# A change to a kernel

A Trainium2 kernel in raw Bass. Each change is traced through the code before it is run; then its result is given, and at the end why.

## The inputs

From the reference program:

~~~python
D_MODEL = 2048
BATCH = 1
SEQ = 512
DEPTH = 1
DEC_BATCH = 1
DEC_SEQ = 32
PAST_LEN = 128
CHUNK = 64
LEFT_CHUNKS = 8
WINDOW = LEFT_CHUNKS * CHUNK
BAND = (LEFT_CHUNKS + 1) * CHUNK
HEAD_DIM = 128
D_A = D_MODEL // 2
N_HEADS_A = D_A // HEAD_DIM
D_M = D_MODEL // 4
N_HEADS_M = D_M // HEAD_DIM
N_MEM = 256
D_RNN = D_MODEL // 4
N_RNN_BLOCKS = 8
RNN_BLOCK = D_RNN // N_RNN_BLOCKS
CONV_B = 4
LRU_C = 8.0
D_FF = 3 * D_MODEL
CONV_F = 3
REL_CLIP = 256
EPS = 1e-6
D_MIX = D_A + D_M + D_RNN
D_IN = 3 * D_A + D_M + 2 * D_RNN
SPLITS = (D_A, 2 * D_A, 3 * D_A, 3 * D_A + D_M, 3 * D_A + D_M + D_RNN)
NEG = -1e30
kernel_name = 'hybrid_stream_chunk_encoder'
~~~

The reference program's inputs, by name, type and shape:

~~~text
x_prompt: float32 [1, 512, 2048]
x_sample: float32 [1, 32, 2048]
cache_a_k: float32 [1, 1, 128, 8, 128]
cache_a_v: float32 [1, 1, 128, 8, 128]
cache_mem_k: float32 [1, 1, 256, 4, 128]
cache_mem_v: float32 [1, 1, 256, 4, 128]
cache_b_conv: float32 [1, 1, 3, 512]
state_b_h: float32 [1, 1, 512]
cache_f_conv: float32 [1, 1, 2, 12288]
mem_prompt: float32 [1, 256, 2048]
g_attn: float32 [1, 2048]
w_in: float32 [1, 2048, 4608]
g_q_a: float32 [1, 128]
g_k_a: float32 [1, 128]
rel_table: float32 [1, 8, 513]
g_q_m: float32 [1, 128]
g_k_m: float32 [1, 128]
g_mem: float32 [1, 2048]
w_mem_kv: float32 [1, 2048, 1024]
conv_b_w: float32 [1, 4, 512]
conv_b_b: float32 [1, 512]
w_rg_a: float32 [1, 8, 64, 64]
b_rg_a: float32 [1, 512]
w_rg_i: float32 [1, 8, 64, 64]
b_rg_i: float32 [1, 512]
lru_lambda: float32 [1, 512]
w_out: float32 [1, 2048, 2048]
g_ffn: float32 [1, 2048]
w_up: float32 [1, 2048, 12288]
conv_f_w: float32 [1, 3, 12288]
conv_f_b: float32 [1, 12288]
w_down: float32 [1, 6144, 2048]
~~~

## The kernel

This version passes the check below. Parts that the changes do not touch are left out, as marked.

~~~python
from contextlib import ExitStack
import concourse.bass as bass
from concourse import mybir
ALU = mybir.AluOpType
ACT = mybir.ActivationFunctionType
F32 = mybir.dt.float32
F32R = mybir.dt.float32r
P = 128
D = 2048
KT = D // P
SEQ, DEC = 512, 32
ROWS = SEQ + DEC
HALF = ROWS // 2
BODY = SEQ - HALF
N_MEM = 256
HA, HM = 8, 4
D_A, D_M, D_RNN = HA * P, HM * P, 512
RT = D_RNN // P
PAST = 128
D_FF = 6144
FT = D_FF // P
CB, CF = 4, 3
K8 = KT // 2
PROD = 7
CHUNKS = 4
K6 = FT // CHUNKS // 2
PAIRS_D = KT // 2
# ... lines 28 to 32 left out
CHUNK = 64
REL = 256
Q_TILES = SEQ // P
# ... lines 36 to 38 left out
U_MEM = 0
U_QX = U_MEM + 2 * HM
U_HEAD = U_QX + 2 * HM
# ... lines 42 to 48 stand in the diff
                  ("g_q_m", 1), ("g_k_m", 1), ("conv_b_w", CB * RT), ("conv_b_b", RT),
                  ("b_rg_a", RT), ("b_rg_i", RT), ("lam", RT), ("h0", RT),
                  ("past_b", (CB - 1) * RT), ("conv_f_w", CF * 2 * FT), ("conv_f_b", 2 * FT),
# ... lines 52 to 55 left out
N_MEMROWS = 0
N_MEMK = 1
N_XROWS = N_MEMK + HM
# ... lines 59 to 84 left out
        for n, step in enumerate(steps):
            table[step] = PROD * c + n
    return table
def encoder(nc, xT, memT, cache_kT, cache_v, cache_mkT, cache_mv, params, rel_table, w_in,
            w_mem_kv, w_rg_a, w_rg_i, w_out, w_up, w_down,
            yT, kT_out, vT_out, mkT_out, mvT_out, b_conv_out, b_h_out, f_conv_out):
    with ExitStack() as ctx:
        def sb(name, shape, dt=F32):
            return ctx.enter_context(nc.sbuf_tensor(name, shape, dt))
        def sem(name):
            return ctx.enter_context(nc.semaphore(name))
# ... lines 96 to 101 left out
        rows = sb("rows", [P, KT, ROWS])
        x_at = here()
        xh = sb("xh", [P, KT, ROWS], F32R)
        xl = sb("xl", [P, KT, ROWS], F32R)
        raw_at = here()
        raw = sb("raw", [P, 2, 16 * P])
        wh_at = here()
        wh = sb("wh", [P, 2, 16 * P], F32R)
        wl_at = here()
# ... lines 111 to 115 left out
        mean_rows = sb("mean_rows", [P, P])
        f_last = sb("f_last", [P, 2 * FT, 4])
        overlay = nc.sbuf_base
        def place(cursor, name, shape, dt=F32):
            size = 4
            for n in shape[1:]:
                size *= n
            t = nc.alloc_sbuf_tensor_at(name, shape, dt, offset=overlay + cursor[0])
            cursor[0] += -(-size // 32) * 32
            return t
        at_a = [0]
# ... lines 127 to 129 left out
        behind_z = list(at_a)
        sq_high = place(at_a, "sq_high", [P, 2, HALF], F32R)
        sq_low = place(at_a, "sq_low", [P, 2, HALF], F32R)
        sq, sd = place(behind_z, "sq", [P, 2, HALF]), place(behind_z, "sd", [P, 2, HALF])
# ... lines 134 to 146 stand in the diff
        scale_q = place(at_a, "scale_q", [P, 2])
        lam = place(at_a, "lam", [P, 7, RT])
        row_max = place(at_a, "row_max", [P, TILES])
        row_neg = place(at_a, "row_neg", [P, TILES])
# ... lines 151 to 155 left out
        def over(name, shape, offset, dt=F32):
            return nc.alloc_sbuf_tensor_at(name, shape, dt, offset=offset)
# ... lines 158 to 189 left out
        pair1_d = over("pair1_d", [P, 4, K6 * P], rows_at)
        stage = [over("stage0", [P, 2, ROWS], rows_at + 16 * K6 * P),
                 over("stage1", [P, 2, ROWS], x_at + 5 * slot_size)]
        y_rest = over("y_rest", [P, 2, ROWS], u_at + slot_size)
# ... lines 194 to 205 stand in the diff
        means = slots[3]
        ext_dram = nc.dram_tensor("bias_by_distance", [HA, EXT], F32, kind="Internal")
# ... lines 208 to 210 left out
        raw_loaded = [sem("raw_loaded0"), sem("raw_loaded1")]
        hi_split = sem("hi_split")
        lo_split = sem("lo_split")
        tile_ready = sem("tile_ready")
        tile_read = sem("tile_read")
        xhi = sem("xhi")
        xlo = sem("xlo")
        rows_used = sem("rows_used")
        params_in = sem("params_in")
        conv_f_in = sem("conv_f_in")
        mem_in = [sem(f"mem_in{n}") for n in range(4)]
        x_in = [sem(f"x_in{n}") for n in range(4)]
# ... lines 223 to 231 left out
        gates_in = sem("gates_in")
        consts = sem("consts")
        set_apart = sem("set_apart")
# ... lines 235 to 241 stand in the diff
        lam_exp = sem("lam_exp")
        squares = sem("squares")
        squares_low = sem("squares_low")
        means_ready = sem("means_ready")
# ... lines 246 to 317 left out
        def col(name, n=0):
            if isinstance(n, int):
                return par[:, PAR[name] + n:PAR[name] + n + 1]
            return par[:, bass.ds(n + PAR[name], 1)]
        def halves(ap):
            return ap.rearrange("p (c n) -> p c n", c=2)
        def k_major(w):
            return w.rearrange("(k p) n -> p k n", p=P)
# ... lines 326 to 335 left out
        def mem_bank(t):
            return slots[t % 2][:, t // 2 % 2, 0:N_MEM]
        def mem_vT(n):
            return vT[:, n % 2 * N_MEM:(n % 2 + 1) * N_MEM]
# ... lines 340 to 347 stand in the diff
            if g < FT:
                return quarter[g % 2][:, q, :]
# ... lines 350 to 356 left out
        def tiles_of(d):
            p = d % PAIRS_D
            first = p if p < 4 else p + 4
            return first, first + 4
        def two_tiles(d):
            first, second = tiles_of(d)
# ... lines 363 to 376 left out
        class Chain:
            def __init__(self, engine, semaphore):
                self.engine, self.semaphore, self.n, self.more = engine, semaphore, 0, 0
            def link(self, instruction):
                self.n += 1
                instruction.then_inc(self.semaphore, 1)
                self.engine.wait_ge(self.semaphore, self.n + self.more)
            def enter(self, i, per):
                self.at, self.per, self.more = self.n, per, per * i
            def leave(self, rounds):
                assert self.n - self.at == self.per, (self.n - self.at, self.per)
                self.n, self.more = self.n + self.per * (rounds - 1), 0
        block = ctx.enter_context(nc.Block())
# ... lines 390 to 403 stand in the diff
                n = keys.shape[1] // P
                sp.dma_start(past[:, a % 2, 0:n, :].rearrange("p c n -> p (c n)"),
                             keys).then_inc(past_in[a % 2], 16)
# ... lines 407 to 413 stand in the diff
                          cache_mv.rearrange("(c p) h d -> h p c d", p=P)[m])
            def head_loads(h, hr, flips=0, logits=0):
# ... lines 416 to 433 left out
            def store_k(h, hr, more=0):
                sp.wait_ge(normed, N_HEAD + 2 * h + 2 + 2 * more)
                apart(sp, more)
                store(kT_out, hr, kT[:, :], k_out)
            def store_v(h, hr, more=0):
                sp.wait_ge(tile_read, U_HEAD + PER_H * (h + 1) + PER_H * more)
                apart(sp, more)
# ... lines 441 to 466 stand in the diff
                    half = slice(CHUNK * b, CHUNK * (b + 1))
                    sp.dma_start(rg[half, g, :, half],
                                 w.rearrange("(t b) i j -> b i t j", b=2)[b]).then_inc(gates_in, 16)
            sp.dma_start(par[:, n_early:], params[:, n_early:]).then_inc(conv_f_in, 16)
            def store_mem_k(n):
                sp.wait_ge(normed, N_MEMK + n + 1)
                sp.dma_start(mkT_out[n], memk[:, n, :]).then_inc(mk_out, 16)
            def store_mem_v(n):
                sp.wait_ge(tile_read, HM + n + 1)
# ... lines 476 to 519 left out
            load(U_OUT, out_w(0))
            load(U_OUT + 1, out_w(1))
            load(U_OUT + 2, out_w(2))
            sp.wait_ge(mixed, RT)
# ... lines 524 to 531 stand in the diff
            def spill(k):
                sp.wait_ge(tile_read, U_OUT + k + 1)
                if k >= 4:
                    sp.wait_ge(spilled[k % 4], 16 * (k // 4))
                sp.dma_start(k_major(yT)[:, k, :], rows[:, k, :]).then_inc(spilled[k % 4], 16)
            def load_quarter(i, q):
                first = i * P + q // 2 * D_FF
                sp.dma_start(quarter[i % 2][:, q, :].rearrange("p (k n) -> p k n", k=K8),
                             k_major(w_up)[:, q % 2 * K8:(q % 2 + 1) * K8, first:first + P]
                             ).then_inc(quarter_in[i % 2][q], 16)
# ... lines 542 to 552 stand in the diff
                spill(k)
            sp.wait_ge(t_lo, 4)
# ... lines 555 to 600 left out
            for g in range(CELLS - 1):
                first = PROD * ((g - FT + PAIRS_D) // PAIRS_D)
# ... lines 603 to 677 left out
        def _(pool):
            chain = Chain(pool, pool_step)
            nc.gpsimd.memset(mean_rows[:], 1.0 / D).then_inc(consts, 1)
            nc.gpsimd.memset(z[:, 0, 0:P], 1.0 / P).then_inc(consts, 1)
            nc.gpsimd.memset(eps[:], EPS).then_inc(consts, 1)
            nc.gpsimd.memset(zero[:], 0.0).then_inc(consts, 1)
            chain.link(nc.gpsimd.memset(ident[:], 0.0))
# ... lines 685 to 722 stand in the diff
                nc.gpsimd.memset(bias[0:CHUNK, h % 2, SEQ - CHUNK:SEQ], MASKED).then_inc(bias_masked, 1)
            mask(0)
# ... lines 725 to 727 left out
            mask(HA - 1)
            pool.wait_ge(flip_read, flips_before(HM + HA))
# ... lines 730 to 736 stand in the diff
                tile = rows[:, k, :]
                if k:
# ... lines 739 to 742 left out
                if k:
                    nc.gpsimd.tensor_tensor(sum1[:], sum1[:], sq1[:], ALU.add).then_inc(sums_x1, 1)
# ... lines 745 to 776 left out
            def add_to_y(i):
# ... lines 778 to 787 left out
                nc.gpsimd.dma_start(two_tiles(d), stage[d % 2][:], accum_op=ALU.add).then_inc(y_out[d % 2], 16)
# ... lines 789 to 797 left out
                    make_t(FT - 1)
            add_to_y(CELLS - 2)
# ... lines 800 to 810 stand in the diff
                    ready(k)
                    src, dst = rows[:, k, first:end], xh[:, k, first:end]
                    if gain is None:
                        nc.scalar.copy(dst, src).then_inc(xhi, 1)
                    else:
                        nc.scalar.mul(dst, src, col(gain, k)).then_inc(xhi, 1)
                    if between and k == at:
                        between()
            def square(n, u, more=0, tiles=0, width=ROWS):
                act.wait_ge(tile_read, u + 1 + tiles)
                act.wait_ge(means_ready, n + more)
                src, dst = (z[:], sq_high[:]) if width == ROWS else \
                    (z[:, 0, 0:width], sq[:, 0, 0:width])
                nc.scalar.activation(dst, src, ACT.Square).then_inc(squares, 1)
            def root(n, more=0, width=ROWS, out=sd):
                act.wait_ge(means_ready, n + 1 + more)
                if n > 0:
                    act.wait_ge(normed, n + more)
                if width == ROWS:
                    dst, src = out[:], means[:, :, 0:HALF]
                else:
                    dst, src = out[:, 0, 0:width], means[:, 0, 0:width]
                nc.scalar.activation(dst, src, ACT.Sqrt, bias=eps[:]).then_inc(roots_ready, 1)
            def exps(a, t, more=0):
                act.wait_ge(logits_ready, TILES * a + t + 1 + TILES * more)
                n, w = (P if t < Q_TILES else DEC), keys(a, t)
                nc.scalar.activation(prob[t][0:n, 0:w], prob[t][0:n, 0:w], ACT.Exp,
                                     bias=row_neg[0:n, t:t + 1],
                                     accum_out=row_sum[0:n, t:t + 1]).then_inc(exps_ready, 1)
            def read_prob(a, t, more=0):
# ... lines 841 to 843 left out
                if t < Q_TILES:
                    n = keys(a, t)
                    nc.scalar.copy(probT[:, at:at + n], flip[:, 0:n]).then_inc(flip_read, 1)
                elif a < HM:
                    nc.scalar.copy(probT[:, at:at + 2 * DEC], flip[:, 0:2 * DEC]).then_inc(flip_read, 1)
                else:
                    chain.link(nc.scalar.copy(probT[:, at:at + DEC], flip[:, 0:DEC]))
                    nc.scalar.copy(probT[0:DEC, at + DEC:at + 2 * DEC],
                                   flip[0:DEC, DEC:2 * DEC]).then_inc(flip_read, 1)
            def read_v(h, s, more=0):
# ... lines 854 to 857 left out
                else:
                    nc.scalar.copy(v_rows[0:DEC, Q_TILES, :], flip[0:DEC, 0:P]).then_inc(flip_read, 1)
# ... lines 860 to 885 left out
            def recurrence(j, beat, last=False):
                if (beat == 2) != last:
                    return
                if beat == 0:
# ... lines 890 to 894 left out
                    nc.scalar.activation(xc[:, SEQ:ROWS], xb[:, at:at + DEC], ACT.Identity,
                                         bias=b, scale=w).then_inc(b_tap, 1)
                if beat in (2, 3):
                    n = beat - 2
                    act.wait_ge(gate_ready, 2 * j + n + 1)
                    nc.scalar.activation(halves((ga, gi)[n]), means[:, :, 0:HALF], ACT.Sigmoid,
                                         bias=col(("b_rg_a", "b_rg_i")[n], j)).then_inc(gate_open, 1)
# ... lines 902 to 907 left out
                if beat == 5:
                    act.wait_ge(ratio_ready, j + 1)
                    nc.scalar.activation(tan, tan, ACT.Sqrt, bias=zero[:]).then_inc(scale_ready, 1)
            def head_norm(beat, h, q_or_k, i=0):
# ... lines 912 to 914 left out
                else:
                    root(n, 4 * i)
            chain = Chain(act, act_step)
            act.wait_ge(consts, 6)
# ... lines 919 to 961 stand in the diff
                if m >= 1:
                    hi(u + 1)
# ... lines 964 to 1017 left out
            def gelu_gate(j):
                act.wait_ge(tile_read, U_GB + j + 1)
# ... lines 1020 to 1024 left out
                if beat in (7, 11):
                    gelu_gate(beat // 4 - 1)
            hi(U_OUT)
# ... lines 1028 to 1034 stand in the diff
                    gelu_gate(3)
                if k >= HA + HM:
                    act.wait_ge(mixed, k - HA - HM + 1)
            split_rows(None, 0, ROWS, o_ready, 11, lambda: hi(U_OUT + 1))
            def hi_x1(k):
                f, n = form_of(k)
                act.wait_ge(tile_read, U_OUT + k + 1)
                if f:
                    nc.scalar.mul(bh[:, 2, n, :], rows[:, k, HALF:ROWS], col("g_ffn", k)).then_inc(b22_hi, 1)
# ... lines 1044 to 1047 left out
                nc.scalar.mul(bh[:, f, n, :], rows[:, k, 0:HALF], col("g_ffn", k)).then_inc(x1_hi, 1)
            def scale_x1(k):
# ... lines 1050 to 1052 left out
                nc.scalar.mul(rows[:, k, :], rows[:, k, :], col("g_ffn", k)).then_inc(x1_scaled, 1)
            def hi_t(dst, src):
                nc.scalar.copy(dst, src).then_inc(t_hi, 1)
            def hi_op(p, i):
                n = at(p, i)
                if n < 2:
                    act.wait_ge(tile_ready, U_END - 1)
                elif n == 2:
                    act.wait_ge(rows_used, X1_UPPER)
# ... lines 1062 to 1074 left out
            def keep_a(i):
# ... lines 1076 to 1078 left out
                if i == 0:
                    act.wait_ge(tile_ready, U_END)
# ... lines 1081 to 1219 left out
        @block.vector
        def _(dve):
# ... lines 1222 to 1230 stand in the diff
                for k in tiles:
                    dve.wait_ge(xhi, count + k + 1)
                    src, high, dst = (t[:, k, first:end] for t in (rows, xh, xl))
                    if gain is None:
                        ins = nc.vector.tensor_tensor(dst, src, high.bitcast(F32), ALU.subtract)
                    else:
                        ins = nc.vector.scalar_tensor_tensor(dst, src, col(gain, k), high.bitcast(F32),
                                                             ALU.mult, ALU.subtract)
                    ins.then_inc(xlo, 1)
                    if between and k == at:
                        between()
# ... lines 1242 to 1245 left out
            def read_z(u, n, more=0, norms=0, width=ROWS):
                dve.wait_ge(normed, n + norms)
                dve.wait_ge(tile_ready, u + 1 + more)
# ... lines 1249 to 1252 left out
                nc.vector.tensor_tensor(dst, src, r, ALU.mult).then_inc(tile_read, 1)
            def read_v(u, v, more=0, more_v=0, width=ROWS):
# ... lines 1255 to 1265 left out
                dve.wait_ge(tile_ready, u + 1 + more)
# ... lines 1267 to 1270 left out
                nc.vector.tensor_tensor(dst, src, r, ALU.mult).then_inc(tile_read, 1)
# ... lines 1272 to 1280 left out
            def square_low(u, count, more=0, norms=0):
                dve.wait_ge(tile_read, u + 1 + more)
# ... lines 1283 to 1322 left out
            def recurrence(j, beat):
                def tap(k):
                    return col("conv_b_w", k * RT + j)
                if beat == 0:
# ... lines 1327 to 1334 left out
                    nc.vector.tensor_tensor(xb[:, at:at + DEC], src[:, 1, BODY:HALF],
                                            rstd[:, 1, BODY:HALF], ALU.mult).then_inc(tile_read, 1)
                    dve.wait_ge(tile_read, u + 1)
# ... lines 1338 to 1342 left out
                if beat == 1:
                    dve.wait_ge(b_tap, j + 1)
                    dve.wait_ge(xb_ready, j + 1)
                    for k in range(CB - 2, -1, -1):
# ... lines 1347 to 1349 left out
                        ins = nc.vector.scalar_tensor_tensor(xc[:, SEQ:ROWS], xb[:, at:at + DEC],
# ... lines 1351 to 1353 left out
                    ins.then_inc(conv_ready, 1)
# ... lines 1355 to 1372 left out
            dve.wait_ge(consts, 6)
# ... lines 1374 to 1377 left out
            link(v.tensor_scalar(L[2], raw_lam, -1.0, None, ALU.mult))
            link(v.tensor_tensor(L[0], L[2], raw_lam, ALU.max))
            v.tensor_scalar(L[2], L[2], 0.0, None, ALU.max)
# ... lines 1381 to 1389 stand in the diff
            link(v.tensor_tensor(L[4], L[1], L[3], ALU.mult))
            link(v.tensor_tensor(L[5], L[4], L[4], ALU.mult))
            link(v.tensor_scalar(L[3], L[5], 1.0 / 15, 1.0 / 13, ALU.mult, ALU.add))
# ... lines 1393 to 1399 left out
            dve.wait_ge(table_in, 16)
            flat = Q_TILES * P - 1 - REL
# ... lines 1402 to 1424 stand in the diff
                    for beat in range(4):
                        recurrence(m - 1, beat)
                        if beat == 0:
                            lo(u + 1)
# ... lines 1429 to 1473 left out
            def read_g(j):
                if j == 0:
                    dve.wait_ge(normed, N_X1ROWS)
                dve.wait_ge(tile_ready, U_GB + j + 1)
                v.tensor_tensor(z[:], psum(U_GB + j), rstd[:], ALU.mult
                                ).then_inc(tile_read, 1)
# ... lines 1480 to 1494 left out
            lo(U_OUT)
            read_g(2)
            mix_g(2)
# ... lines 1498 to 1505 stand in the diff
                if isinstance(mm, int):
                    x = halves(rows[:, mm, :])
                else:
                    x = rows[:, bass.ds(mm, 1), :].rearrange("p o (c n) -> p (o c) n", c=2)
                v.tensor_tensor(x, psum(t), x, ALU.add).then_inc(tile_read, 1)
# ... lines 1511 to 1787 left out
        def _(pe):
            mm = nc.tensor.matmul
            def products(out, weights, high, low, first, last):
                w_high, w_low = weights
                for c, (dst, hs, ls) in enumerate(zip(out, high, low)):
                    mm(dst, w_high, hs, start=first, stop=False)
                    mm(dst, w_high, ls, start=False, stop=False)
# ... lines 1795 to 1813 stand in the diff
                        pe.wait_ge(xlo, first + k + 1)
                    ins = products(out, [x[:, k, :] for x in w], [xh[:, k, a:b] for a, b in n],
                                   [xl[:, k, a:b] for a, b in n], k == 0, k == KT - 1)
                    if k == KT // 2 - 1 and stage_ends:
                        ins.then_inc(rows_used, 1)
                    if k == KT - 1:
                        ins.then_inc(tile_ready, 1)
                    if k % 4 == 3:
                        between(k // 4)
            def mean(n, matrix, square, more=0, width=ROWS):
                if n > 0:
                    pe.wait_ge(roots_ready, n + more)
                if width < ROWS:
                    mm(means[:, 0, 0:width], matrix, square[:, 0:width],
                       start=True, stop=True).then_inc(means_ready, 1)
                    return
                for c in range(2):
                    ins = mm(means[:, c, 0:HALF], matrix, square[:, c * HALF:(c + 1) * HALF],
                             start=True, stop=True)
                ins.then_inc(means_ready, 1)
# ... lines 1834 to 1838 left out
            def head_mean(n, count, more=0):
                pe.wait_ge(squares_low, count + more)
                pe.wait_ge(roots_ready, n + more)
                for c in range(2):
                    mm(means[:, c, 0:HALF], mean_head[:], sq_high[:, c, :], start=True, stop=False)
                    ins = mm(means[:, c, 0:HALF], mean_head[:], sq_low[:, c, :], start=False, stop=True)
                ins.then_inc(means_ready, 1)
            def score(a, t, more=0):
# ... lines 1847 to 1856 left out
                if t < Q_TILES:
                    key = memk[:, a, :] if a < HM else kT[:, 0:keys(a, t)]
                    ins = mm(scores[:, 0:keys(a, t)], q[:, t * P:(t + 1) * P], key, start=True, stop=True)
                elif a < HM:
                    ins = mm(scores[0:DEC, 0:N_MEM], q[:, SEQ:ROWS], cached, start=True, stop=True)
                else:
                    mm(scores[0:DEC, 0:PAST], q[:, SEQ:ROWS], cached[:, 0:PAST], start=True, stop=True)
                    ins = mm(scores[0:DEC, PAST:PAST + DEC], q[:, SEQ:ROWS], kT[:, SEQ:ROWS],
# ... lines 1865 to 1872 left out
            def flip_prob(a, t, more=0):
# ... lines 1874 to 1884 left out
                ins.then_inc(flip_ready, 1)
            def flip_memory(m):
                pe.wait_ge(tile_read, HM + m + 1)
                flip_free(m)
                for c in range(2):
                    ins = turn(flip[:, c * P:(c + 1) * P], mem_vT(m)[:, c * P:(c + 1) * P])
                ins.then_inc(flip_ready, 1)
            def flip_v(h, s, more=0):
                pe.wait_ge(tile_read, U_HEAD + PER_H * (h + 1) + PER_H * more)
                flip_free(flips_before(HM + h) + s, PER_A * more)
                if s == 0:
                    for t in range(Q_TILES):
                        ins = turn(flip[:, t * P:(t + 1) * P], vT[:, t * P:(t + 1) * P])
                else:
                    ins = turn(flip[0:DEC, 0:P], vT[:, SEQ:ROWS])
                ins.then_inc(flip_ready, 1)
            def output(a, s, more=0):
                flip_free(flips_before(a + 1) - 2 + s, PER_A * more)
                if s == 0:
                    for t in range(Q_TILES):
                        n = keys(a, t) // P
                        for c in range(n):
                            value = memv[:, a, c, :] if a < HM else v_rows[:, c, :]
                            at = probT_at(a, t) + c * P
                            ins = mm(flip[:, t * P:(t + 1) * P], value, probT[:, at:at + P],
                                     start=c == 0, stop=c == n - 1)
                else:
                    at = probT_at(a, Q_TILES)
                    mm(flip[:, 0:DEC], past[:, a % 2, 2, :], probT[:, at:at + DEC], start=True, stop=False)
                    if a < HM:
                        ins = mm(flip[:, 0:DEC], past[:, a % 2, 3, :], probT[:, at + DEC:at + 2 * DEC],
                                 start=False, stop=True)
                    else:
                        ins = mm(flip[:, 0:DEC], v_rows[0:DEC, Q_TILES, :],
                                 probT[0:DEC, at + DEC:at + 2 * DEC], start=False, stop=True)
                ins.then_inc(flip_ready, 1)
# ... lines 1921 to 1927 left out
            def band_head(h, beat, i=0):
# ... lines 1929 to 1933 left out
                if 3 <= beat < 3 + TILES:
                    flip_prob(a, beat - 3, more)
# ... lines 1936 to 1941 stand in the diff
                    pe.wait_ge(gate_open, 2 * j + n)
                for c in range(2):
                    ins = mm(means[:, c, 0:HALF], rg[:, n, j, :], xc[:, c * HALF:(c + 1) * HALF],
                             start=True, stop=True)
                ins.then_inc(gate_ready, 1)
            pe.wait_ge(consts, 6)
            def mem_between(u):
# ... lines 1949 to 1955 stand in the diff
                        if what == "k":
                            mem_mean(m)
                        else:
# ... lines 1959 to 1967 stand in the diff
                    if m == 0:
                        if beat == 2:
# ... lines 1970 to 1976 stand in the diff
                    memory_head(m - 1, beat)
                    if beat in (2, 3):
                        gate(m - 1, beat - 2)
                def x_b_between(beat, m=m):
                    if beat == (1 if m else 2):
                        if m:
                            pe.wait_ge(gate_open, 2 * m)
# ... lines 1984 to 1990 stand in the diff
                    b = 4 * n + beat
                    if h == 0:
                        if b == 0:
                            output(HM - 2, 1)
                        if b < 8:
                            memory_head(HM - 1, b)
                        if b == 8:
                            output(HM - 1, 1)
                        if b in (2, 3):
                            gate(HM - 1, b - 2)
                    if b in (5, 9):
                        if h == 0:
                            pe.wait_ge(gate_open, 2 * RT)
                        qk = b // 4 - 1
                        head_mean(N_HEAD + 2 * h + qk, HM + 2 * h + qk + 1, 4 * i)
                    if h >= 1:
                        band_head(h - 1, b, i)
# ... lines 2008 to 2014 left out
                        head_unit(h, n, i)
            for j in range(RT):
# ... lines 2017 to 2023 stand in the diff
                if i == 0:
                    ready, count = {1: (x1_lo, K8), 2: (x1_lo, KT), 5: (t_lo, 1), 6: (t_lo, 3),
                                    7: (t_lo, 4), 4: (t_lo, 5), 3: (b22_lo, 1)}[p]
                    pe.wait_ge(ready, count)
# ... lines 2028 to 2031 left out
                if p in (1, 2) and i == 0:
                    pe.wait_ge(tile_read, U_END - 2 + p)
# ... lines 2034 to 2044 left out
                tiles = width(i) // P
                for k in range(tiles):
# ... lines 2047 to 2049 left out
                    ins = mm(out, w_low, high[:, k, :], start=False, stop=k == tiles - 1, skip_group_check=True)
                ins.then_inc(product, 1)
# ... lines 2052 to 2085 left out
    parts = [tiles(a["g_attn"][0]), tiles(a["g_mem"][0]), tiles(a["g_ffn"][0]),
             tiles(a["g_q_a"][0]), tiles(a["g_k_a"][0]), tiles(a["g_q_m"][0]), tiles(a["g_k_m"][0]),
             tiles(a["conv_b_w"][0]), tiles(a["conv_b_b"][0]), tiles(a["b_rg_a"][0]),
             tiles(a["b_rg_i"][0]), tiles(a["lru_lambda"][0]), tiles(a["state_b_h"][0, 0]),
             past(a["cache_b_conv"][0, 0]), tiles(a["conv_f_w"][0]), tiles(a["conv_f_b"][0]),
             past(a["cache_f_conv"][0, 0])]
# ... lines 2092 to 2128 left out
~~~

## The check

Each version is built for the chip and then run in the instruction-level simulator with its race detector on. The run must end, and the outputs must be finite and agree with the reference within bounds. A version can fail by a data race, a semaphore race, a deadlock, NaN or inf, wrong values, a read of memory that it has not written, or a refusal by the build. The simulator fills memory that was never written with NaN and refuses most reads of bytes that still belong to an earlier tile.

## Change 1, to the kernel above

~~~diff
--- before.py
+++ after.py
@@ -42,7 +42,7 @@
 U_GB = U_HEAD + 3 * HA
 U_OUT = U_GB + RT
 U_END = U_OUT + KT
-X1_UPPER = 3
+X1_UPPER = 2
 PAR = {}
 _n = 0
 for _name, _w in (("g_attn", KT), ("g_mem", KT), ("g_ffn", KT), ("g_q_a", 1), ("g_k_a", 1),
@@ -134,13 +134,15 @@
         vT = place(at_a, "vT", [P, ROWS])
         memk = place(at_a, "memk", [P, HM, N_MEM])
         memv = place(at_a, "memv", [P, HM, 2, P])
+        probT = place(at_a, "probT", [P, 10 * P + 2 * DEC])
+        mem_x_at = overlay + at_a[0]
         qT = place(at_a, "qT", [P, ROWS])
         kT = place(at_a, "kT", [P, ROWS])
         v_rows = place(at_a, "v_rows", [P, TILES, P])
         prob = [place(at_a, f"prob{t}", [P, max(t + 1, 2) * P]) for t in range(Q_TILES)]
         prob.append(place(at_a, "prob_s", [P, N_MEM]))
-        probT = place(at_a, "probT", [P, 10 * P + 2 * DEC])
         bias = place(at_a, "bias", [P, 2, SEQ])
+        assert overlay + at_a[0] >= mem_x_at + 4 * KT * N_MEM
         past = place(at_a, "past", [P, 2, 4, P])
         rg = place(at_a, "rg", [P, 2, RT, P])
         xb = place(at_a, "xb", [P, ROWS + 2 * (CB - 1)])
@@ -194,12 +196,14 @@
         assert u_at + slot_size + 8 * ROWS <= rows_at + KT * ROWS * 4 and 5 * slot_size + 8 * ROWS <= 8 * form
         xc, ga, gi, dec, tan = (rows[:, n, :] for n in range(5))
         q_m = [rows[:, 5, :], rows[:, 6, :]]
-        sum0, sq0 = qT[:, :], kT[:, :]
-        mem_squares = [t[:, c, 0:N_MEM] for t in (z, sq, sd) for c in range(2)]
-        mem_squares += [vT[:, 0:N_MEM], vT[:, N_MEM:2 * N_MEM]]
-        x_squares = [bias[:].rearrange("p c n -> p (c n)"), past[:].rearrange("p a c n -> p (a c n)"),
-                   v_rows[:].rearrange("p t n -> p (t n)"), xb[:, CB - 1:]]
-        x_squares = [t[:, 0:ROWS] for t in x_squares]
+        mem_x = over("mem_x", [P, KT, N_MEM], mem_x_at)
+        mem_sq = over("mem_sq", [P, KT, N_MEM], wl_at)
+        mem_sum = z[:, 1, 0:N_MEM]
+        mem_w = [over(f"mem_w{n}", [P, 16 * P], a + 64 * P * half) for n, (a, half) in
+                 enumerate(((wh_at, 0), (wh_at, 1), (raw_at, 0), (raw_at, 1),
+                            (wh_at, 0), (wh_at, 1), (wl_at, 0), (wl_at, 1)))]
+        x_sum = past[:].rearrange("p a c n -> p (a c n)")[:, 0:ROWS]
+        x_sq = [xb[:, CB - 1:CB - 1 + ROWS], rg[:].rearrange("p g t n -> p (g t n)")[:, 0:ROWS]]
         spread, table = probT[0:HA, 0:EXT], probT[0:HA, EXT:EXT + 2 * REL + 1]
         slots = [ctx.enter_context(nc.psum_tensor(f"out{n}", [P, 2, 512], F32)) for n in range(4)]
         scores, flip = slots[2][:, 0, :], slots[2][:, 1, :]
@@ -235,7 +239,11 @@
         pool_step = sem("pool_step")
         dve_step = sem("dve_step")
         act_step = sem("act_step")
-        row_squares = sem("row_squares")
+        mem_w_in = [sem(f"mem_w_in{n}") for n in range(U_QX)]
+        mem_squared = sem("mem_squared")
+        mem_scaled = sem("mem_scaled")
+        x_squared = sem("x_squared")
+        x_summed = sem("x_summed")
         sums_ready = sem("sums_ready")
         prepared = sem("prepared")
         lam_ready = sem("lam_ready")
@@ -340,8 +348,8 @@
         def mem_steps(u):
             return {3: [("k", 0)], 4: [("k", 1)], 5: [("k", 2)], 6: [("k", 3), ("v", 0)],
                     7: [("v", 1), ("v", 2)]}.get(u, [])
-        def x_early(u):
-            return {6: range(0, 6), 7: range(6, KT)}.get(u, range(0))
+        def x_tiles(u):
+            return range(4 * (u - 3), 4 * (u - 2)) if u < U_QX - 1 else range(0)
         def form_of(k):
             return k // K8, k % K8
         def quarter_of(g, q):
@@ -390,14 +398,24 @@
         @block.sync
         def _(sp):
             def load(u, src, more=0):
-                if u >= 2:
-                    sp.wait_ge(hi_split, u - 1 + more)
-                    sp.wait_ge(lo_split, u - 1 + more)
+                if u < U_QX + 2:
+                    sp.wait_ge(tile_ready, u - 5)
+                else:
+                    sp.wait_ge(hi_split, u - U_QX - 1 + more)
+                    sp.wait_ge(lo_split, u - U_QX - 1 + more)
                     apart(sp, more)
                 sp.dma_start(raw[:, u % 2, :].rearrange("p (k n) -> p k n", k=src.shape[1]),
                              src).then_inc(raw_loaded[u % 2], 16)
-            def mem_w(c):
-                return k_major(w_mem_kv)[:, :, c * P:(c + 1) * P]
+            def load_mem_w(u):
+                if u in (4, 5):
+                    sp.wait_ge(tile_ready, u - 3)
+                if u in (6, 7):
+                    sp.wait_ge(sums_ready, 1)
+                sp.dma_start(mem_w[u][:].rearrange("p (k n) -> p k n", k=KT),
+                             k_major(w_mem_kv)[:, :, u * P:(u + 1) * P]).then_inc(mem_w_in[u], 16)
+            def load_x(n):
+                sp.dma_start(rows[:, 4 * n:4 * n + 4, :],
+                             k_major(xT)[:, 4 * n:4 * n + 4, :]).then_inc(x_in[n], 16)
             def in_w(c):
                 return k_major(w_in)[:, :, bass.ds(c, P)]
             def load_past(a, keys, values):
@@ -407,7 +425,7 @@
                 sp.dma_start(past[:, a % 2, 2:2 + n, :], values).then_inc(past_in[a % 2], 16)
             def m_past(m):
                 if m == 0:
-                    sp.wait_ge(sums_ready, 2)
+                    sp.wait_ge(means_ready, N_XROWS + 1)
                 if m >= 2:
                     sp.wait_ge(flip_ready, flips_before(m - 1))
                 load_past(m, cache_mkT[m],
@@ -441,26 +459,25 @@
                 store(vT_out, hr, vT[:, :], v_out)
             n_early = PAR["conv_f_w"]
             sp.dma_start(par[:, 0:n_early], params[:, 0:n_early]).then_inc(params_in, 16)
-            load(0, mem_w(0))
+            load_mem_w(0)
             for n in range(4):
-                sp.dma_start(rows[:, 4 * n:4 * n + 4, 0:N_MEM],
+                sp.dma_start(mem_x[:, 4 * n:4 * n + 4, :],
                              k_major(memT)[:, 4 * n:4 * n + 4, :]).then_inc(mem_in[n], 16)
-            load(1, mem_w(1))
+            load_mem_w(1)
+            load_mem_w(2)
+            load_x(0)
+            load_mem_w(3)
+            load_x(1)
+            load_mem_w(4)
+            load_x(2)
             sp.dma_start(table, rel_table).then_inc(table_in, 16)
-            load(2, mem_w(2))
-            load(3, mem_w(3))
-            load(4, mem_w(4))
+            load_mem_w(5)
+            load_x(3)
+            load_mem_w(6)
+            load_mem_w(7)
+            load(U_QX, in_w(3 * D_A))
             sp.wait_ge(spread_ready, 1)
             sp.dma_start(ext_dram.ap(), spread).then_inc(ext_stored, 16)
-            sp.wait_ge(xhi, KT)
-            sp.wait_ge(xlo, KT)
-            sp.wait_ge(sums_ready, 1)
-            for n in range(4):
-                sp.dma_start(rows[:, 4 * n:4 * n + 4, :],
-                             k_major(xT)[:, 4 * n:4 * n + 4, :]).then_inc(x_in[n], 16)
-                if n < 3:
-                    load(5 + n, mem_w(5 + n))
-            load(U_QX, in_w(3 * D_A))
             sp.wait_ge(rg_zeroed, 1)
             for g, w in enumerate((w_rg_a, w_rg_i)):
                 for b in range(2):
@@ -524,8 +541,8 @@
             sp.dma_start(b_conv_out, b_last[:]).then_inc(small_out, 16)
             sp.dma_start(b_h_out, h_last[:]).then_inc(small_out, 16)
             load(U_OUT + 3, out_w(3))
-            sp.wait_ge(xhi, 4 * KT)
-            sp.wait_ge(xlo, 4 * KT)
+            sp.wait_ge(xhi, 2 * KT)
+            sp.wait_ge(xlo, 2 * KT)
             for n in range(4):
                 sp.dma_start(rows[:, 4 * n:4 * n + 4, :],
                              k_major(xT)[:, 4 * n:4 * n + 4, :]).then_inc(x_again[n], 16)
@@ -542,11 +559,11 @@
             for n in range(4, KT):
                 load(U_OUT + n, out_w(n))
                 spill(n - 4)
-            sp.wait_ge(lo_split, U_END - 1)
+            sp.wait_ge(lo_split, U_END - U_QX - 1)
             load_quarter(0, 0)
             load_quarter(0, 1)
             spill(KT - 4)
-            sp.wait_ge(lo_split, U_END)
+            sp.wait_ge(lo_split, U_END - U_QX)
             load_quarter(0, 2)
             load_quarter(0, 3)
             for k in range(KT - 3, KT):
@@ -685,38 +702,22 @@
             nc.gpsimd.affine_select(out=ident[:], in_=ident[:], compare_op=ALU.not_equal, fill=1.0,
                                     base=0, pattern=[[-1, P]], channel_multiplier=1
                                     ).then_inc(consts, 1)
+            nc.gpsimd.memset(xb[:, 0:CB - 1], 0.0).then_inc(consts, 1)
+            for k in range(1, KT):
+                pool.wait_ge(mem_squared, k + 1)
+                first = mem_sq[:, 0, :] if k == 1 else mem_sum
+                add = nc.gpsimd.tensor_tensor(mem_sum, first, mem_sq[:, k, :], ALU.add)
+                if k < KT - 1:
+                    chain.link(add)
+            add.then_inc(sums_ready, 1)
+            for k in range(1, KT):
+                pool.wait_ge(x_squared, k + 1)
+                if k > 1:
+                    pool.wait_ge(x_summed, k - 1)
+                first = x_sq[0] if k == 1 else x_sum
+                nc.gpsimd.tensor_tensor(x_sum, first, x_sq[k % 2], ALU.add).then_inc(x_summed, 1)
+            pool.wait_ge(x_summed, KT - 1)
             nc.gpsimd.memset(rg[:], 0.0).then_inc(rg_zeroed, 1)
-            nc.gpsimd.memset(xb[:, 0:CB - 1], 0.0).then_inc(consts, 1)
-            def sum_squares(total, square, width, ready, squared=[]):
-                for k in range(KT):
-                    ready(k)
-                    tile = rows[:, k, 0:width]
-                    if k == 0:
-                        chain.link(nc.gpsimd.tensor_tensor(total[:, 0:width], tile, tile, ALU.mult))
-                        continue
-                    if k < KT - len(squared):
-                        term = square[:, 0:width]
-                        chain.link(nc.gpsimd.tensor_tensor(term, tile, tile, ALU.mult))
-                    else:
-                        term = squared[k - KT]
-                    add = nc.gpsimd.tensor_tensor(total[:, 0:width], total[:, 0:width], term, ALU.add)
-                    if k < KT - 1:
-                        chain.link(add)
-                add.then_inc(sums_ready, 1)
-            def mem_ready(k):
-                if k < KT - len(mem_squares):
-                    pool.wait_ge(mem_in[k // 4], 16)
-                else:
-                    pool.wait_ge(row_squares, k - (KT - len(mem_squares)) + 1)
-            sum_squares(sum0, sq0, N_MEM, mem_ready, mem_squares)
-            pool.wait_ge(sums_ready, 1)
-            pool.wait_ge(means_ready, N_MEMROWS + 1)
-            def x_ready(k):
-                if k < KT - len(x_squares):
-                    pool.wait_ge(x_in[k // 4], 16)
-                else:
-                    pool.wait_ge(row_squares, len(mem_squares) + k - (KT - len(x_squares)) + 1)
-            sum_squares(sum0, sq0, ROWS, x_ready, x_squares)
             def mask(h, i=0):
                 pool.wait_ge(bias_in[h % 2], 16 * (h // 2 + 1) + 16 * i)
                 apart(pool, i)
@@ -730,7 +731,7 @@
             pool.wait_ge(mixed, RT)
             pool.wait_ge(k_out, 16 * HA)
             pool.wait_ge(v_out, 16 * HA)
-            pool.wait_ge(xlo, 4 * KT)
+            pool.wait_ge(xlo, 2 * KT)
             pool.wait_ge(small_out, 16 * 2)
             def square_x1(k):
                 pool.wait_ge(tile_read, U_OUT + k + 1)
@@ -800,11 +801,10 @@
         @block.scalar
         def _(act):
             def hi(u, more=0, tiles=0):
-                if u:
-                    act.wait_ge(hi_split, u + more)
-                act.wait_ge(raw_loaded[u % 2], 16 * (u // 2 + 1) + 8 * more)
-                if u >= 2:
-                    act.wait_ge(tile_ready, u - 1 + tiles)
+                if u > U_QX:
+                    act.wait_ge(hi_split, u - U_QX + more)
+                act.wait_ge(raw_loaded[u % 2], 16 * ((u - U_QX) // 2 + 1) + 8 * more)
+                act.wait_ge(tile_ready, u - 3 if u < U_QX + 2 else u - 1 + tiles)
                 nc.scalar.copy(wh[:, u % 2, :], raw[:, u % 2, :]).then_inc(hi_split, 1)
             def split_rows(gain, first, end, ready, at=11, between=None, tiles=range(KT)):
                 for k in tiles:
@@ -919,43 +919,34 @@
             act.wait_ge(params_in, 16)
             act.wait_ge(prepared, 1)
             nc.scalar.activation(lam[:, 1, :], lam[:, 0, :], ACT.Exp, scale=-1.0).then_inc(lam_exp, 1)
-            hi(0)
-            split_rows("g_mem", 0, N_MEM, lambda k: act.wait_ge(mem_in[k // 4], 16))
-            hi(1)
-            for n, term in enumerate(mem_squares):
-                nc.scalar.activation(term, rows[:, KT - len(mem_squares) + n, 0:N_MEM], ACT.Square
-                                     ).then_inc(row_squares, 1)
+            for k in range(KT):
+                act.wait_ge(mem_in[k // 4], 16)
+                nc.scalar.activation(mem_sq[:, k, :], mem_x[:, k, :], ACT.Square).then_inc(mem_squared, 1)
             def read_mem_v(n):
                 act.wait_ge(flip_ready, n + 1)
                 nc.scalar.copy(memv[:, n], flip[:, 0:N_MEM].rearrange("p (c n) -> p c n", c=2)
                                ).then_inc(flip_read, 1)
-            def x_ready(k):
+            def split_x(k):
                 act.wait_ge(x_in[k // 4], 16)
-            hi(2)
-            hi(3)
+                nc.scalar.mul(xh[:, k, :], rows[:, k, :], col("g_attn", k)).then_inc(xhi, 1)
+                if k >= 2:
+                    act.wait_ge(x_summed, max(1, k - 2))
+                nc.scalar.activation(x_sq[k % 2], rows[:, k, :], ACT.Square).then_inc(x_squared, 1)
             root(N_MEMROWS, width=N_MEM)
             for u in range(3, U_QX):
-                hi(u + 1)
+                heads = [n for what, n in mem_steps(u) if what == "k"]
+                for n in heads:
+                    square(N_MEMK + n, n, width=N_MEM)
+                for k in x_tiles(u):
+                    split_x(k)
+                for n in heads:
+                    root(N_MEMK + n, width=N_MEM)
                 for what, n in mem_steps(u):
-                    if what == "k":
-                        square(N_MEMK + n, n, width=N_MEM)
-                        root(N_MEMK + n, width=N_MEM)
-                tiles = x_early(u)
-                split_rows("g_attn", N_MEM, ROWS, x_ready, tiles=tiles[:6])
-                if u in (6, 7):
-                    read_mem_v(u - 6)
-                split_rows("g_attn", N_MEM, ROWS, x_ready, tiles=tiles[6:])
-            for n, term in enumerate(x_squares):
-                nc.scalar.activation(term, rows[:, KT - len(x_squares) + n, :], ACT.Square
-                                     ).then_inc(row_squares, 1)
-            def x_rest_ready(k):
-                if k == 0:
-                    act.wait_ge(rows_used, 1)
-                if k == KT // 2:
-                    act.wait_ge(tile_ready, U_QX)
-            split_rows("g_attn", 0, N_MEM, x_rest_ready, tiles=range(KT // 4))
-            read_mem_v(2)
-            split_rows("g_attn", 0, N_MEM, x_rest_ready, 11, lambda: hi(U_QX + 1), range(KT // 4, KT))
+                    if what == "v":
+                        read_mem_v(n)
+                if u == U_QX - 2:
+                    hi(U_QX)
+            hi(U_QX + 1)
             read_mem_v(HM - 1)
             for m in range(HM):
                 u = U_QX + 2 * m
@@ -1028,7 +1019,7 @@
             gelu_gate(2)
             def o_ready(k):
                 if k == 0:
-                    act.wait_ge(rows_used, 2)
+                    act.wait_ge(rows_used, 1)
                     act.wait_ge(flip_read, flips_before(HM + HA))
                 if k == KT // 2:
                     act.wait_ge(tile_ready, U_OUT)
@@ -1222,9 +1213,11 @@
             chain = Chain(dve, dve_step)
             link = chain.link
             def lo(u, more=0):
-                if u:
-                    dve.wait_ge(lo_split, u + more)
-                dve.wait_ge(hi_split, u + 1 + more)
+                if u > U_QX:
+                    dve.wait_ge(lo_split, u - U_QX + more)
+                if u < U_QX + 2:
+                    dve.wait_ge(tile_ready, u - 1)
+                dve.wait_ge(hi_split, u - U_QX + 1 + more)
                 nc.vector.tensor_tensor(wl[:, u % 2, :], raw[:, u % 2, :],
                                         wh[:, u % 2, :].bitcast(F32), ALU.subtract).then_inc(lo_split, 1)
             def split_rows(count, gain, first, end, at=11, between=None, tiles=range(KT)):
@@ -1381,9 +1374,10 @@
             v.tensor_copy(mean_head[:], z[:, 0, 0:P])
             v.tensor_scalar(scale_q[:, 0:1], col("g_q_a"), P ** -0.5, None, ALU.mult)
             v.tensor_scalar(scale_q[:, 1:2], col("g_q_m"), P ** -0.5, None, ALU.mult).then_inc(prepared, 1)
-            lo(0)
-            split_rows(0, "g_mem", 0, N_MEM)
-            lo(1)
+            for k in range(KT):
+                dve.wait_ge(mem_squared, k + 1)
+                v.tensor_scalar(mem_x[:, k, :], mem_x[:, k, :], col("g_mem", k), None, ALU.mult
+                                ).then_inc(mem_scaled, 1)
             dve.wait_ge(lam_exp, 1)
             link(v.tensor_scalar(L[3], L[1], 2.0, None, ALU.add))
             link(v.reciprocal(L[3], L[3]))
@@ -1402,23 +1396,20 @@
             v.tensor_copy(spread[:, 0:flat], table[:, 2 * REL:2 * REL + 1].to_broadcast([HA, flat]))
             v.tensor_copy(spread[:, flat:EXT], table[:, 2 * REL:2 * REL - (EXT - flat):-1]
                           ).then_inc(spread_ready, 1)
-            lo(2)
-            lo(3)
             row_factor(N_MEMROWS, sd, N_MEM)
             for u in range(3, U_QX):
-                for step, (what, n) in enumerate(mem_steps(u)):
+                for what, n in mem_steps(u):
                     if what == "k":
                         read_z(n, N_MEMK + n, width=N_MEM)
                     else:
                         read_v(HM + n, n, width=N_MEM)
-                    if step == 0:
-                        lo(u + 1)
+                split_rows(0, "g_attn", 0, ROWS, tiles=x_tiles(u))
+                for what, n in mem_steps(u):
                     if what == "k":
                         normalise(N_MEMK + n, memk[:, n, :], col("g_k_m"), width=N_MEM)
-                split_rows(KT, "g_attn", N_MEM, ROWS, tiles=x_early(u))
-            split_rows(2 * KT, "g_attn", 0, N_MEM, tiles=range(KT // 4))
+            lo(U_QX)
             read_v(U_QX - 1, HM - 1, width=N_MEM)
-            split_rows(2 * KT, "g_attn", 0, N_MEM, 11, lambda: lo(U_QX + 1), range(KT // 4, KT))
+            lo(U_QX + 1)
             for m in range(HM):
                 u = U_QX + 2 * m
                 if m >= 1:
@@ -1498,8 +1489,8 @@
             def last_gate():
                 read_g(3)
                 mix_g(3)
-            split_rows(3 * KT, None, 0, ROWS, KT // 2 - 1, last_gate, range(KT // 2))
-            split_rows(3 * KT, None, 0, ROWS, 11, lambda: lo(U_OUT + 1), range(KT // 2, KT))
+            split_rows(KT, None, 0, ROWS, KT // 2 - 1, last_gate, range(KT // 2))
+            split_rows(KT, None, 0, ROWS, 11, lambda: lo(U_OUT + 1), range(KT // 2, KT))
             def add_mix(m, mm, more=0):
                 t = U_OUT + m
                 dve.wait_ge(tile_ready, t + 1 + more)
@@ -1795,19 +1786,28 @@
                 for c, (dst, hs) in enumerate(zip(out, high)):
                     ins = mm(dst, w_low, hs, start=False, stop=last)
                 return ins
-            def unit(u, between=lambda beat: None, more=0, first=None, width=ROWS, tiles=None, bank=None,
+            def mem_unit(u, between):
+                pe.wait_ge(mem_w_in[u], 16)
+                if u >= 4:
+                    pe.wait_ge(tile_read, u - 3)
+                for k in range(KT):
+                    if u == 0:
+                        pe.wait_ge(mem_scaled, k + 1)
+                    ins = mm(mem_bank(u), mem_w[u][:, k * P:(k + 1) * P], mem_x[:, k, :],
+                             start=k == 0, stop=k == KT - 1)
+                    if k == KT - 1:
+                        ins.then_inc(tile_ready, 1)
+                    if k % 4 == 3:
+                        between(k // 4)
+            def unit(u, between=lambda beat: None, more=0, first=None, tiles=None, bank=None,
                      stage_ends=False):
-                pe.wait_ge(lo_split, u + 1 + more)
+                pe.wait_ge(lo_split, u - U_QX + 1 + more)
                 t = u
                 tiles = more if tiles is None else tiles
                 slot = slots[t % 2] if bank is None else slots[bank]
-                reuse = 4 if t < U_QX else 2
-                if t >= reuse:
-                    pe.wait_ge(tile_read, t - reuse + 1 + tiles)
-                n = [(0, width)] if width < HALF else [(0, HALF), (HALF, ROWS)]
+                pe.wait_ge(tile_read, t - 1 + tiles)
+                n = [(0, HALF), (HALF, ROWS)]
                 out = [slot[:, c, 0:b - a] for c, (a, b) in enumerate(n)]
-                if width < HALF:
-                    out = [mem_bank(t)]
                 w = [buf[:, u % 2, :].rearrange("p (k n) -> p k n", k=KT) for buf in (wh, wl)]
                 for k in range(KT):
                     if first is not None:
@@ -1936,6 +1936,8 @@
                 if beat in (8, 9):
                     output(a, beat - 8, more)
             def gate(j, n):
+                if j == 0 and n == 0:
+                    pe.wait_ge(gates_in, 16 * 4)
                 pe.wait_ge(conv_ready, j + 1)
                 pe.wait_ge(roots_ready, N_QM + j + 1)
                 if j or n:
@@ -1949,7 +1951,7 @@
                 def between(beat):
                     if u == 2 and beat == 1:
                         pe.wait_ge(sums_ready, 1)
-                        mean(N_MEMROWS, mean_rows[:], sum0, width=N_MEM)
+                        mean(N_MEMROWS, mean_rows[:], mem_sum, width=N_MEM)
                     for n, (what, m) in enumerate(mem_steps(u)):
                         if beat != (2, 3)[n]:
                             continue
@@ -1959,9 +1961,7 @@
                             flip_memory(m)
                 return between
             for u in range(U_QX):
-                unit(u, mem_between(u), width=N_MEM, first=0 if u == 0 else None,
-                     stage_ends=u == U_QX - 1)
-            pe.wait_ge(gates_in, 16 * 4)
+                mem_unit(u, mem_between(u))
             for m in range(HM):
                 u = U_QX + 2 * m
                 def q_between(beat, m=m):
@@ -1970,7 +1970,7 @@
                             flip_memory(HM - 1)
                         if beat == 3:
                             pe.wait_ge(sums_ready, 2)
-                            mean(N_XROWS, mean_rows[:], sum0)
+                            mean(N_XROWS, mean_rows[:], x_sum)
                         return
                     if beat == 0 and m >= 2:
                         output(m - 2, 1)
@@ -1984,7 +1984,7 @@
                         head_mean(N_QM + m, m + 1)
                     if m:
                         memory_head(m - 1, 4 + beat)
-                unit(u, q_between, first=2 * KT if m == 0 else None)
+                unit(u, q_between, first=0 if m == 0 else None)
                 unit(u + 1, x_b_between)
             def head_unit(h, n, i=0):
                 def between(beat):
@@ -2017,7 +2017,7 @@
                 unit(U_GB + j, lambda beat, j=j: band_head(HA - 1, 4 * j + beat),
                      stage_ends=j == RT - 1)
             for m in range(KT):
-                unit(U_OUT + m, first=3 * KT if m == 0 else None, stage_ends=m == KT - 1)
+                unit(U_OUT + m, first=KT if m == 0 else None, stage_ends=m == KT - 1)
             pe.wait_ge(flip_read, flips_before(HM + HA))
             def multiply(p, i):
                 n = at(p, i)
~~~

### Trace

1. Hunks in order.
- `X1_UPPER` goes 3 to 2.
- `probT` moves before `qT`, and `mem_x_at` marks the start of `qT`. An assert covers 16 KiB of overlay.
- New views: `mem_x`, `mem_sq` (on `wl`), `mem_sum` (in `z`), eight `mem_w` (on `wh`, `raw`, `wl`), `x_sum` (in `past`), `x_sq` (in `xb`, `rg`).
- `row_squares` is dropped. `mem_w_in[8]`, `mem_squared`, `mem_scaled`, `x_squared` and `x_summed` are added.
- `x_early` becomes `x_tiles`.
- SP: `load` waits are rebased by `U_QX`, `load_mem_w` and `load_x` are added, `m_past(0)` waits on `means_ready`, the prologue is reordered, and the xhi/xlo/lo_split counts are lowered.
- Pool: `sum_squares` is replaced by two loops of adds, and the `rg` memset comes after them.
- ACT: `hi` counts, squares of memory, `split_x`, and `rows_used` 2 to 1.
- DVE: `lo` counts, scaling of `mem_x`, splits of whole x tiles.
- PE: `mem_unit`, a simpler `unit`, the `gates_in` wait moved into `gate`, `mem_sum` and `x_sum` as mean operands, and first counts.

2. Overlay space. `mem_x` needs 4·16·256 = 16384 bytes. From `qT`: 2176 + 2176 + 2560 + (1024+1024+1536+2048) + 1024 + 4096 = 17664. The assert holds, and `mem_x` ends inside `bias`. `mem_sq` takes 16384 bytes, exactly the two `wl` halves of 8192. Each `mem_w` takes 16·128·4 = 8192 bytes, and `64 * P * half` steps by 8192.

3. Does any weight load land on bytes still in use? U_QX = 8. `mem_w[4]` reuses `wh` half 0 after `tile_ready` 1 and `mem_w[5]` reuses half 1 after 2, so units 0 and 1 have ended. `mem_w[6]` and `[7]` lie on `mem_sq` and wait for `sums_ready` 1, after Pool's last add. `load(8)` waits `tile_ready` 3 (unit 2 read raw half 0), and `load(9)` waits 4. `hi(8)` waits 5 and `hi(9)` waits 6. `lo(8)` waits `tile_ready, 7` and `lo(9)` 8, the units that read `wl`. All are matched to the right unit.

4. Are the memory squares ordered? ACT squares `mem_x[:, k]` and increments `mem_squared`. DVE scales the same tile in place after `mem_squared` k+1, and unit 0 waits `mem_scaled` k+1. Pool at k=1 reads `mem_sq[:,0]` and `[:,1]` after count 2. Middle adds go through `chain.link`, which waits on completion. At k=15 the loop leaves `add` unlinked and `add.then_inc(sums_ready, 1)` follows. `sums_ready` is now 1.

5. Is `z` clobbered? `mem_sum` is `z[:, 1, 0:256]`. The consts sit in `z[:, 0, 0:P]`, and width-256 squares read `z[:, 0, 0:width]`. The halves are disjoint. `mean(N_MEMROWS, ..., mem_sum, width=N_MEM)` follows `sums_ready` 1, in unit 2 at beat 1, so it is met.

6. PSUM banks of the memory units. `mem_bank(u)` uses slot u%2, bank u//2%2. Unit 4 returns to unit 0's bank and waits `tile_read, 1`; unit 7 waits 4. Unit 8 takes all of slot 0 and waits `tile_read, 7`. DVE's reads run in order u = 0, 1, 2, 3, 4, 5, 6, so units 4 and 6 are read by then.

7. The x squares. `split_x(2)` waits `x_summed` max(1,0)=1, and add 1 has read both `x_sq` buffers. k=3 also waits 1, which covers x_sq[1]. k=4 waits 2, and add 2 read x_sq[0]. k=15 waits 13, and add 13 read x_sq[1]. Pool at k=1 waits `x_squared` 2, and ACT issues squares 0 and 1 with no such wait. There is no circle here. The adds accumulate in `x_sum` and each waits for `x_summed` k-1. The final count is 15. `pool.wait_ge(x_summed, KT - 1)` then frees `rg` for its memset.

8. Who tells PE that `x_sum` is complete? The removed `sum_squares` ended in `add.then_inc(sums_ready, 1)` and was called twice, for memory (value 1) and for x (value 2). The new x loop ends in `.then_inc(x_summed, 1)` on every trip. Only the memory loop keeps a `sums_ready` increment. The consumer line in `q_between` is unchanged: `pe.wait_ge(sums_ready, 2)`, followed by `mean(N_XROWS, mean_rows[:], x_sum)`.

9. Could another increment supply the second count? Every printed increment of `sums_ready` is the one in step 4, worth 1. The x1 sums increment `sums_x1`. `Chain.link` increments `pool_step`. Formerly the counts 1 and 2 were exactly the two calls, and no printed line adds a third. Nothing is claimed of unprinted lines beyond this: Pool's work after `pool.wait_ge(mixed, RT)` lies far behind the PE wait and could not come in time.

10. Does PE reach that wait? Unit 8 needs `lo_split` 1, from `lo(8)` after unit 6. It needs `tile_read` 7, and `xhi`/`xlo` up to 16 with `first=0`. `x_tiles(3..6)` gives tiles 0-15, so both counts reach 16. At m=0, after k=15, `between(3)` runs and beat 3 reaches the wait. The value is 1, the demand is 2, and PE stops there.

11. What stands behind it? `mean(N_XROWS)` would give `means_ready` 6, the value SP's new `m_past(0)` waits for (`N_XROWS + 1`, N_XROWS = 5). SP also stops. ACT needs the x mean and DVE its root. The Trainium skill's page on debugging hangs lists an unsatisfiable set of semaphore waits as a cause of a kernel hang, and this is one.

12. Remaining places. Consts: `mean_rows`, `z`, `eps`, `zero`, `ident` and `xb` make 6, as the waits ask. `rows_used` loses the one increment that came from `stage_ends` at U_QX-1, so 2 to 1 and `X1_UPPER` 3 to 2 agree. `xhi` totals 16 then 32, matching `2 * KT` and `first=KT`. `gate(0, 0)` regains `gates_in`. `raw_loaded` counts restart at `(u - U_QX) // 2 + 1`, which is right, as raw is first loaded through `load` at u=8. The bias loads onto the end of `mem_x` are in lines left out.

13. Could a race come first? The accesses before PE's stop, in steps 3 to 7, are each ordered by a named wait, and operands are SBUF on Pool and PSUM only for PE, ACT and DVE. The missing count is certain on every schedule. The forecast is a hang, with PE waiting for `sums_ready` to reach 2.

Verdict before the run: it deadlocks (chance of passing: 3 in 100).

### Result

The version deadlocked.

~~~text
DeadlockException: Deadlock detected!
simulate(): machine quiescent with 7 timeline(s) still parked — deadlock:
  The program has branches, so an instruction said to be still to come may never run.
  Core 0: PE is stuck at I-12284 (EventSemaphore, just before kernel.py:1831): sums_ready (Sem151) is 1 and must be >= 2. Everything found on this core that adds to it has run; PL I-1536 (TensorTensor, kernel.py:709) is the last in program order.
  Core 0: ACT is stuck at I-2472 (EventSemaphore, just before kernel.py:833): means_ready (Sem157) is 5 and must be >= 6. PE I-12286 (Matmult, kernel.py:1831) would add 1, but comes 2 instructions after I-12284, where PE is stuck; 13 more instructions would add to it.
  Core 0: SP is stuck at I-208 (DMACopy, kernel.py:423): means_ready (Sem157) is 5 and must be >= 6. PE I-12286 (Matmult, kernel.py:1831) would add 1, but comes 2 instructions after I-12284, where PE is stuck; 13 more instructions would add to it.
  Core 0: PL is stuck at I-1584 (Memset, kernel.py:724): bias_in0 (Sem127) is 0 and must be >= 16. SP I-244 (DMACopy, kernel.py:439) would add 16, but comes 24 instructions after I-208, where SP is stuck; 1 more instruction would add to it.
  Core 0: DVE is stuck at I-6797 (Reciprocal, kernel.py:1283): roots_ready (Sem158) is 5 and must be >= 6. ACT I-2473 (Activation, kernel.py:833) would add 1, but comes 1 instruction after I-2472, where ACT is stuck; 13 more instructions would add to it.
~~~

## Trying a fix

Steps 8 to 10 found it: PE wants `sums_ready` 2, but Pool's only increment gives 1. The completed x sum is now announced by `x_summed`, which its fifteen adds raise to `KT - 1`. PE must wait on that count; ACT, SP, DVE and Pool are parked behind it.

~~~diff
--- before.py
+++ after.py
@@ -1970,5 +1970,5 @@
                             flip_memory(HM - 1)
                         if beat == 3:
-                            pe.wait_ge(sums_ready, 2)
+                            pe.wait_ge(x_summed, KT - 1)
                             mean(N_XROWS, mean_rows[:], x_sum)
                         return
~~~

The fifteenth add raises `x_summed` to 15 and no later printed instruction raises it, so PE reads a finished `x_sum`. `means_ready` then reaches 6 and frees ACT and SP, with DVE and Pool behind them. No space or other count changes. The risk is a second fault past this point, above all a left-out wait on `sums_ready` 2 or on an old split count, or a race over the reused `past`, `xb`, `rg` and overlay bytes. The printed counts agree. Chance of passing: 85 in 100.

The patched version passed the check.

The run confirms that fifteen increments of `x_summed` satisfy PE and that no second fault hid behind the stop; the patched version was not run on a chip. The patch cures the fault. It waits for exactly the adds that build `x_sum`, adds no order beyond the one the old wait intended, and gives up no part of the change. The forecast's risk of a wait in left-out lines was a guess; none stopped this run.

## Why change 1 failed

The rule that decides the case comes from the code: a wait above the sum of a semaphore's increments never ends. Before the change, the two calls of `sum_squares` each ended in one increment of `sums_ready`, so the second also told PE that the x sum was complete. The Trainium skill's page on debugging hangs names unsatisfiable semaphore waits as a cause of hangs, so a chip would hang too; not run there.

The trace in hindsight. The forecast was right. Steps 8 and 10 decided it and hold, and step 11 named the stops of SP and of the roots that the message then showed. Recounted: the overlay sum of 17664 bytes, the `x_summed` waits 1, 1, 2 and 13, and the six increments of `consts` hold.

Step 9 left unprinted increments open; the message closes this, since everything found that adds has run. Step 12's remark on the bias loads onto `mem_x` rested on left-out lines; the passing check of the patched version showed no race there. Step 13's ordering claim rested partly on such lines.

To carry over. When a change removes increments of a semaphore or moves them to another one, as here where a helper that incremented on each call became separate loops, recount the old semaphore's total and check every wait left on it against that total.
